# A change to a kernel

A Trainium2 kernel in Tile. Each change is traced through the code before it is run; then its result is given, and at the end why.

## The inputs

From the reference program:

~~~python
D_MODEL = 1024
BATCH = 1
SEQ = 512
DEPTH = 1
CHUNK = 64
N_META = 16
HEAD_DIM = 64
D_RW = D_MODEL // 2
H_RW = D_RW // HEAD_DIM
D_FX = D_MODEL // 2
H_FX = D_FX // HEAD_DIM
LORA_W = 64
LORA_A = 64
LORA_G = 128
D_FF = 4 * D_MODEL
QBLK = 128
C_RW = 3 * D_RW + LORA_W + LORA_A + LORA_G
C_FX = 3 * D_FX + H_FX
C_GATE = 2 * D_MODEL
C_IN = C_RW + C_FX + C_GATE
NORM_EPS = 1e-6
GN_EPS = 64e-5
DECAY_OFFSET = 0.5
kernel_name = "rwkv7_fox_gated_hybrid_trunk"
_drawn_inputs = setup_inputs
def setup_inputs(seed: int = 0) -> dict:
    key = jax.random.key(seed)
    ks = jax.random.split(key, 26)
    nrm = lambda k, shape, s: jax.random.normal(k, shape, jnp.float32) * s
    L = DEPTH
    return {
        "x": nrm(ks[0], (BATCH, SEQ, D_MODEL), 1.0),
        "meta": nrm(ks[1], (N_META, D_MODEL), 1.0),
        "norm_mix": 1.0 + nrm(ks[2], (L, D_MODEL), 0.02),
        "w_in": nrm(ks[3], (L, D_MODEL, C_IN), D_MODEL ** -0.5),
        "b_gate": nrm(ks[4], (L, C_GATE), 0.1),
        "b_f": 1.0 + nrm(ks[5], (L, H_FX), 0.5),
        "tm_mu": jax.random.uniform(ks[6], (L, C_RW), jnp.float32),
        "w0": jax.random.uniform(ks[7], (L, D_RW), jnp.float32, -4.0, 1.0),
        "w_lora_up": nrm(ks[8], (L, LORA_W, D_RW), LORA_W ** -0.5),
        "a0": nrm(ks[9], (L, D_RW), 0.1),
        "a_lora_up": nrm(ks[10], (L, LORA_A, D_RW), LORA_A ** -0.5),
        "g_lora_up": nrm(ks[11], (L, LORA_G, D_RW), LORA_G ** -0.5),
        "k_k": 0.85 + nrm(ks[12], (L, D_RW), 0.05),
        "k_a": 1.0 + nrm(ks[13], (L, D_RW), 0.05),
        "r_k": nrm(ks[14], (L, H_RW, HEAD_DIM), 0.1),
        "lnx_g": 1.0 + nrm(ks[15], (L, D_RW), 0.02),
        "lnx_b": nrm(ks[16], (L, D_RW), 0.02),
        "q_gain": 1.0 + nrm(ks[17], (L, HEAD_DIM), 0.02),
        "k_gain": 1.0 + nrm(ks[18], (L, HEAD_DIM), 0.02),
        "w_out_rw": nrm(ks[19], (L, D_RW, D_MODEL), D_RW ** -0.5),
        "w_out_fx": nrm(ks[20], (L, D_FX, D_MODEL), D_FX ** -0.5),
        "w_o": nrm(ks[21], (L, D_MODEL, D_MODEL), D_MODEL ** -0.5),
        "norm_mlp": 1.0 + nrm(ks[22], (L, D_MODEL), 0.02),
        "w_up": nrm(ks[23], (L, D_MODEL, D_FF), D_MODEL ** -0.5),
        "w_down": nrm(ks[24], (L, D_FF, D_MODEL), D_FF ** -0.5),
    }
def setup_inputs(seed=0):
    import zlib
    import numpy as np
    out = dict(_drawn_inputs(seed))
    spreads = {}
    factors = {'norm_mix': 3.954,
     'b_gate': 3.612,
     'a0': 4.921,
     'k_k': 64.0,
     'k_a': 3.592,
     'lnx_g': 186.686,
     'lnx_b': 196.254,
     'q_gain': 38.164,
     'k_gain': 38.022,
     'norm_mlp': 12.945}
    for name, (base, spread) in spreads.items():
        noise = np.random.default_rng([zlib.crc32(name.encode()), seed]).standard_normal(out[name].shape)
        drawn = base * np.exp(spread * noise) if base else spread * noise
        out[name] = __import__('jax').numpy.asarray(drawn.astype(out[name].dtype))
    for name, factor in factors.items():
        out[name] = (out[name] * factor).astype(out[name].dtype)
    return out
~~~

## The kernel

This version passes the check below. Parts that the changes do not touch are left out, as marked.

~~~python
import bisect
import math
from contextlib import ExitStack, nullcontext
import concourse.bass as bass
import concourse.tile as tile
from concourse import mybir
from concourse._compat import with_exitstack
F32 = mybir.dt.float32
F32R = mybir.dt.float32r
BF16 = mybir.dt.bfloat16
I32 = mybir.dt.int32
AF = mybir.ActivationFunctionType
ALU = mybir.AluOpType
AX = mybir.AxisListType
PSUM = bass.MemoryType.PSUM
DRAM = bass.MemoryType.DRAM
T = 528
NM = 16
S = 512
TP = 576
PADT = TP - T
NCH = 9
HT = T // 2
KB = 8
CDEC = math.exp(-0.5)
SLICES = (4, 4, 4, 4)
FIRST = (0, 4, 8, 12)
C_MU = 0
C_W0 = 14
C_A0 = 18
C_KK = 22
C_KA = 26
C_RK = 30
C_LG = 34
C_LB = 38
C_QG = 42
C_KG = 43
C_BG = 44
C_BF = 60
C_GN = 61
C_FL = 69
N_PAR = C_FL + 64
B_LORA = 0
B_GD = 1
B_PAIR = 2
B_GATE = 2 + 24
def bc(ap, dim, n):
    shape = list(ap.shape)
    shape.insert(dim, n)
    return ap.unsqueeze(dim).to_broadcast(shape)
class Clock:
    SLACK = 0.15
    HOP = 0.15
    RATE = {"DVE": (0.18, 1.06e-3), "Activation": (0.25, 0.85e-3), "Pool": (0.30, 2.1e-3)}
    def __init__(self, nc):
        self.nc = nc
        self.seen = len(nc.cur_bb.bb.instructions)
        self.pe = 0.0
        self.form = None
        self.urgent = False
        self.spans, self.w, self.r, self.free, self.rings = {}, {}, {}, {}, {}
    def last(self, name):
        return max(self.w.get(name, 0.0), self.r.get(name, 0.0))
    def ring(self, tag, n, bufs):
        ring = self.rings.get(tag, [])
        return max([self.last(ring[j]) for j in range(len(ring) - bufs, len(ring) - bufs + n) if 0 <= j < len(ring)] + [0.0])
    def ready(self, *aps):
        return max([self.w.get(a.tensor.name, 0.0) for a in aps] + [0.0])
    def book(self, eng, at, cost):
        sp = self.spans.setdefault(eng, [])
        for j in range(max(bisect.bisect_left(sp, (at, at)) - 1, 0), len(sp)):
            if sp[j][0] - at >= cost or (self.urgent and sp[j][0] > at):
                break
            at = max(at, sp[j][1])
        bisect.insort(sp, (at, at + cost))
        return at
# ... lines 77 to 93 left out
            def cols(a):
                return math.prod(n for _, n in a.ap[1:])
# ... lines 96 to 121 left out
class Turns:
    ROOM = {0: 0.0, 1: 0.8, 2: 1.5, 3: 1.5, 4: 2.5, 8: 0.5}
    def __init__(self, tc, clock):
        self.tc, self.clock, self.streams, self.count = tc, clock, [], 0
    def add(self, rank, stream):
        self.count += 1
        self.streams.append([rank, self.count, stream, None])
        self.streams.sort(key=lambda s: s[:2])
# ... lines 130 to 150 left out
def kernel_body(ctx, tc, ht, x, win, par, cst, gain, lora, wout, wo, wup, wdn, out, dbg=None):
    nc = tc.nc
    dbg = dbg or {}
    mm = nc.tensor.matmul
    act = nc.scalar.activation
    V, G, A = nc.vector, nc.gpsimd, nc.scalar
    def dump(name, ap):
        if name in dbg:
            nc.sync.dma_start(dbg[name], ap)
    cp = ctx.enter_context(tc.tile_pool(name="cp", bufs=1))
    wp = ctx.enter_context(tc.tile_pool(name="wp", bufs=2))
    dr = ctx.enter_context(tc.tile_pool(name="dr", bufs=1, space=DRAM))
    cs = cp.tile([128, 576], F32, name="cs")
    pr = cp.tile([128, N_PAR], F32, name="pr")
    ident, ones_blk, tmask, cmask = (cs[:, 128 * i:128 * i + 128] for i in range(4))
    mask16 = cs[:, 512:]
    pr1 = cp.tile([128, 14], F32, name="pr1")
    prh = cp.tile([128, 4, 4], F32, name="prh")
    qg8 = cp.tile([128, 1], F32, name="qg8")
    eps = cp.tile([128, 1], F32, name="eps")
    even = cp.tile([128, 2], F32, name="even")
    smask = cp.tile([128, NCH, 64], BF16, name="smask")
    def rsqrt(x, pool, tag, shape, iters=3):
        y = pool.tile(shape, F32, name=tag + "y", tag=tag + "y")
        w = pool.tile(shape, F32, name=tag + "w", tag=tag + "w")
        V.tensor_scalar(y.bitcast(I32), x.bitcast(I32), -0.5, float(0x5F3759DF), ALU.mult, ALU.add)
        c = 1.0
        for _ in range(iters):
            V.tensor_tensor(w, x, y, ALU.mult)
            V.tensor_tensor(w, w, y, ALU.mult)
            V.scalar_tensor_tensor(y, w, 3.0 * c * c, y, ALU.subtract, ALU.mult)
            c = -2.0 * c ** 3
        V.tensor_scalar(y, y, 1.0 / c, None, ALU.mult)
        return y
    def load_h(src, low, tag, bufs):
        raw = wp.tile([128, 512], F32, name=tag + "raw", bufs=bufs[0])
        nc.sync.dma_start(raw, src)
        hi = wp.tile([128, 512], F32R, name=tag + "hi", bufs=bufs[1])
        lo = wp.tile([128, 512], F32R, name=tag + "lo", bufs=bufs[2])
        A.copy(hi, raw)
        low.tensor_tensor(lo, raw, hi.bitcast(F32), ALU.subtract)
        return hi, lo
    def load_w(src, low=(V, V)):
        return [load_h(src[:, 512 * j:512 * j + 512], low[j], "w", (4, 4, 4)) for j in range(2)]
    def wk(w, k):
        return [x[:, 128 * (k % 4):128 * (k % 4) + 128] for x in w[k // 4]]
    def after(ins, prev):
        tc.add_manual_dep(ins.ins, prev.ins.name, mybir.DependencyInfo(mybir.DependencyClass.NoSync, mybir.DependencyReason.DATA),
                          reason="one accumulation at a time")
    table = {"tanh": [], "pin": None}
    def tanh(*args, **kw):
        x = act(*args, func=AF.Tanh, **kw)
        table["tanh"].append(x)
        return x
    def pinned(prev):
        if table["tanh"] or table["pin"] is None:
            p = nc.scalar.preload_act_table_set("natural_log_exp_and_others")
            after(p, prev)
            for x in table["tanh"]:
                after(p, x)
            table["tanh"], table["pin"] = [], p
        return table["pin"]
    def split(hi, lo, x):
        A.copy(hi, x)
        V.tensor_tensor(lo, x, hi.bitcast(F32), ALU.subtract)
    def passes(w, x):
        return ((w[0], x[0]), (w[0], x[1]), (w[1], x[0]))
    yp = ctx.enter_context(tc.tile_pool(name="yp", bufs=1))
    gates_d = [dr.tile([128, S], F32, name=f"gd{i}") for i in range(16)]
    quarters = [[wdn[i][256 * c:256 * c + 256] for c in range(8)] for i in range(4)]
    with ExitStack() as st:
        up = st.enter_context(tc.tile_pool(name="up", bufs=1))
        ps = st.enter_context(tc.tile_pool(name="ps", bufs=2, space=PSUM))
        opening = ["pj", "pj", "ch", "py"]
        def ppj(tag):
            return ps.tile([128, 512], F32, name="pj", tag=tag, bufs=2 if tag == "pj" else 1)
        def psm(name="psm"):
            return ps.tile([128, 512], F32, name=name, tag="sm", bufs=4)
        uhi = up.tile([128, KB, T], F32R, name="uhi")
        ulo = up.tile([128, KB, T], F32R, name="ulo")
        U = (uhi, ulo)
        def proj(blk, evac, parts=((0, HT), (HT, T)), w=None):
            w = w or load_w(win[blk], (G, V))
            for a0, a1 in parts:
                po = ppj(opening.pop(0))[:, :a1 - a0]
                n = 0
                for k in range(KB):
                    for a, b in passes(wk(w, k), U):
                        mm(po, a, b[:, k, a0:a1], start=n == 0, stop=n == 23)
                        n += 1
                evac(po, slice(a0, a1))
        SEQ = ((NM, T),)
        rp = st.enter_context(tc.tile_pool(name="rp", bufs=1))
        def tshift(blk, dst):
            tm = rp.tile([128, 1 + T], F32, name="tm")
            V.memset(tm[:, 0:1], 0.0)
            def evac(po, sl):
                act(tm[:, sl.start + 1:sl.stop + 1], po, AF.Copy, scale=pr[:, C_MU + blk:C_MU + blk + 1])
                V.scalar_tensor_tensor(dst[:, sl], po, pr1[:, blk:blk + 1], tm[:, sl], ALU.mult, ALU.add)
            return evac
        V.memset(eps, 1e-6)
        nc.scalar.preload_act_table_set("natural_log_exp_and_others")
        lhi = up.tile([128, 2, T], F32R, name="lhi")
        llo = up.tile([128, 2, T], F32R, name="llo")
        fF = rp.tile([8, T], F32, name="fF", tag="lc")
        fF_d = dr.tile([8, T], F32, name="fF_d")
        f0 = rp.tile([8, T], F32, name="f0", tag="tha")
        f1 = rp.tile([8, T], F32, name="f1", tag="sq")
        lfs = [rp.tile([128, TP], F32, name=f"lf{i}", tag=("okk", "orr")[i]) for i in range(2)]
        lf, gf = (x[:, :T] for x in lfs)
        with tc.tile_pool(name="xp", bufs=2) as xp:
            ones = xp.tile([128, 128], F32, name="ones", bufs=1)
            V.memset(ones, 1.0)
            xt = [yp.tile([128, KB, HT], F32, name=f"xt{t}", tag=("y_rw", "y_fx")[t]) for t in range(2)]
# ... lines 265 to 272 left out
            wf = [xp.tile([128, 64], F32R, name=f"wf{i}", bufs=1) for i in range(2)]
            split(wf[0], wf[1], pr[:, C_FL:])
            rss = []
            for t in range(2):
                tk = slice(HT * t, HT * t + HT)
                for c in range(4):
                    sq = xp.tile([128, 2, HT], F32, name="sq", bufs=3)
# ... lines 280 to 286 left out
                    for k in range(2):
                        mm(pq, ones, sq[:, k, :], start=c + k == 0, stop=c + k == 4)
                pf = psm("pf")[:8, :HT]
                n = 0
                for k in range(KB):
                    for a, b in passes([x[:, 8 * k:8 * k + 8] for x in wf], U):
                        mm(pf, a, b[:, k, tk], start=n == 0, stop=n == 23)
                        n += 1
                rs = xp.tile([128, HT], F32, name="rs")
# ... lines 296 to 302 left out
                def normed_shift(po, sl):
                    V.tensor_tensor(po, po, rss[sl.start // HT], ALU.mult)
                    shift(po, sl)
# ... lines 306 to 319 left out
            for t in range(2):
                tk = slice(HT * t, HT * t + HT)
                for c in range(4):
                    for k in range(2 * c, 2 * c + 2):
                        V.scalar_tensor_tensor(xt[t][:, k, :], xt[t][:, k, :], pr[:, C_GN + k:C_GN + k + 1], rss[t], ALU.mult, ALU.mult)
                    kk = slice(2 * c, 2 * c + 2)
                    A.copy(uhi[:, kk, tk], xt[t][:, kk, :])
                    V.tensor_tensor(ulo[:, kk, tk], xt[t][:, kk, :], uhi[:, kk, tk].bitcast(F32), ALU.subtract)
        y_rw = yp.tile([128, 4, S], F32, name="y_rw")
        y_fx = yp.tile([128, 4, S], F32, name="y_fx")
# ... lines 330 to 342 left out
        fp = st.enter_context(tc.tile_pool(name="fp", bufs=1))
        Tt = rp.tile([128, 2, NCH, 64], F32, name="Tt")
        G.memset(Tt, 0.0)
        ck = Clock(nc)
        turns = Turns(tc, ck)
        hss = [slice(0, 64), slice(64, 128)]
        def banks(n):
            return ck.ring("sm", n, 4)
        chains, lent = [0], []
        def block_bank():
            free = [(ck.ring("pj", 1, 2), 0, "pj")]
            if not chains[0]:
                free += [(ck.ring(tag, 1, 1), 1, tag) for tag in ("ch", "py")]
            return min(free)
        jobs = []
        asked = [0]
        def ask(rank, blk, begin, parts=((0, HT), (HT, T)), need=None):
            ev = Event()
            jobs.append((rank, asked[0], blk, begin, parts, ev, need))
            jobs.sort(key=lambda j: j[:2])
            asked[0] += 1
            return ev
        def fetch(job):
            raws = []
            for j in range(2):
                raw = wp.tile([128, 512], F32, name="wraw", bufs=4)
                nc.sync.dma_start(raw, win[job[2]][:, 512 * j:512 * j + 512])
                raws.append(raw)
            return job, raws
        converted = []
        def convert(job, raws):
            low = V
            converted.append(job)
            w = []
            for raw in raws:
                hi = wp.tile([128, 512], F32R, name="whi", bufs=4)
                lo = wp.tile([128, 512], F32R, name="wlo", bufs=4)
                A.copy(hi, raw)
                low.tensor_tensor(lo, raw, hi.bitcast(F32), ALU.subtract)
                w.append((hi, lo))
            return job, w
        def projections(total):
            fetched, done = None, 0
            while done < total:
# ... lines 387 to 391 left out
                while cur is not None:
# ... lines 393 to 398 left out
                    for a0, a1 in parts:
                        po = None
                        n = 0
                        for k in range(KB):
# ... lines 403 to 408 left out
                            for a, b in passes(wk(w, k), U):
                                mm(po, a, b[:, k, a0:a1], start=n == 0, stop=n == 23)
                                n += 1
                        evac(po, slice(a0, a1))
                        if tag in lent:
                            lent.remove(tag)
                    ev.done = True
                    done += 1
                    cur = nxt
        def gate_job(i):
            def begin():
                def evac(po, sl):
                    gt = fp.tile([128, S], F32, name="gt")
                    act(gt, po, AF.Identity, bias=pr[:, C_BG + i:C_BG + i + 1])
                    A.dma_start(gates_d[i], gt)
                return evac
            return begin
# ... lines 426 to 429 left out
        def fox_features():
            for p in range(4):
# ... lines 432 to 434 left out
                def ask_normed(blk, parts, name, need=None):
                    d = {}
                    def begin():
                        c0 = parts[0][0]
                        d["f"] = f = fp.tile([128, T - c0], F32, name=name, bufs=2)
                        d["sq"] = sq = fp.tile([128, T], F32, name="fsq", tag="fsq", bufs=2)
                        def evac(po, sl):
                            d["s"] = act(sq[:, sl], po, AF.Square)
                            A.copy(f[:, sl.start - c0:sl.stop - c0], po)
                        return evac
                    d["in"] = ask(2, blk, begin, parts, need)
                    return d
                def normed(d, parts, gcol):
# ... lines 448 to 451 left out
                    for a0, a1 in parts:
                        pq = psm("pssq")[:, :a1 - a0]
                        mm(pq, ones_blk, sq[:, a0:a1], start=True, stop=True)
                        pin = pin or pinned(d["s"])
                        after(act(sq[:, a0:a1], pq, AF.Ln, bias=eps, scale=1.0 / 64), pin)
                    c0 = parts[0][0]
                    act(sq[:, c0:], sq[:, c0:], AF.Exp, scale=-0.5)
                    V.scalar_tensor_tensor(f, f, gcol, sq[:, c0:], ALU.mult, ALU.mult)
                    return f
                whole = ((0, HT), (HT, T))
                dq, dk, d = ask_normed(b0, SEQ, "qa", fox_done[p - 2] if p > 1 else None), ask_normed(b0 + 1, whole, "ka"), {}
                q_done = Event()
                def begin():
                    d["v"] = fp.tile([128, T], F32, name="vf", tag="fsq", bufs=2)
                    return lambda po, sl: A.copy(d["v"][:, sl], po)
                v_in = ask(2, b0 + 2, begin, need=q_done)
                q = yield from normed(dq, SEQ, qg8)
                q_done.done = True
                k = yield from normed(dk, whole, pr[:, C_KG:C_KG + 1])
                yield v_in
                vf = d["v"]
                yield lambda: max(ck.ready(vf), banks(2))
                vt = fp.tile([128, 4, 128], F32, name="vt", bufs=2)
                vm = fp.tile([48, 128], F32, name="vm", bufs=2)
                pv = psm("pv")
                for j in range(4):
                    nc.tensor.transpose(pv[:, 128 * j:128 * j + 128], vf[:, NM + 128 * j:NM + 128 * j + 128], ident)
                A.copy(vt.rearrange("p a b -> p (a b)"), pv)
                pvm = psm("pvm")
                nc.tensor.transpose(pvm[:16, :128], vf[:, :NM], ident)
                for e, hs in enumerate(hss):
                    A.copy(vm[32 * e:32 * e + 16, hs], pvm[:16, hs])
                fox_tiles[p] = q, k, vt, vm
                fox_ready[p].done = True
        def attention():
            for p in range(4):
# ... lines 488 to 490 left out
                pT = [fp.tile([128, 10, 128], F32, name=f"pT{e}") for e in range(2)]
                pTm = fp.tile([48, S], F32, name="pTm")
                for e in range(2):
                    nF = fp.tile([128, T], F32, name=f"nF{e}")
                    nc.sync.dma_start(nF, fF_d[2 * p + e:2 * p + e + 1, :].to_broadcast([128, T]))
                    along.append(nF)
                def scored(i):
# ... lines 498 to 501 left out
                    for a, b in parts:
                        for e, hs in enumerate(hss):
                            sc = psm("psc")[:, :b - a]
                            mm(sc, q[hs, 128 * i:128 * i + 128], k[hs, a:b], start=True, stop=True)
                            scs[e].append((sc, a, b))
                    pes = []
                    for e in range(2):
                        pe = fp.tile([128, T], F32, name="pe", bufs=2)
                        nm = fp.tile([128, 2], F32, name="nm", bufs=3)
                        least = 3e38
                        for x, (sc, a, b) in enumerate(scs[e]):
                            if b == n:
                                V.tensor_tensor(sc[:, b - a - 128:], sc[:, b - a - 128:], cmask, ALU.add)
                            V.tensor_tensor_reduce(pe[:, a:b], sc, along[e][:, a:b], -1.0, least, ALU.add, ALU.min, nm[:, x:x + 1])
                            least = nm[:, x:x + 1]
                        rsum = fp.tile([128, 1], F32, name="rsum", bufs=3)
# ... lines 518 to 522 left out
                def turned(i, pes):
                    for e in range(2):
# ... lines 525 to 527 left out
                        ptm = pt[:16, 384:] if i < 3 else psm("ppm")[:16, :128]
                        nc.tensor.transpose(ptm, pe[:, :NM], ident)
                        for j in range(i + 1):
                            nc.tensor.transpose(pt[:, 128 * j:128 * j + 128], pe[:, NM + 128 * j:NM + 128 * j + 128], ident)
                        pt = pt.rearrange("p (a b) -> p a b", b=128)
                        n = min(i + 1, 3)
                        V.tensor_copy(pT[e][:, i:i + 3 * n - 2:3, :], pt[:, :n, :])
                        A.copy(pTm[m, 128 * i:128 * i + 128], ptm)
                        if i == 3:
                            A.copy(pT[e][:, 7, :], pt[:, 3, :])
                def mixed():
                    yield lambda: max(ck.ready(vt, vm, pTm, *pT), banks(1))
                    py = psm("py")
                    for e, hs in enumerate(hss):
                        mm(py[hs], vm[32 * e:32 * e + 16, hs], pTm[32 * e:32 * e + 16, :], start=True, stop=False)
                    for j, at in enumerate((0, 4, 8, 7)):
                        for e, hs in enumerate(hss):
                            mm(py[hs, 128 * j:], vt[:, j, hs], pT[e][:, at:at + 4 - j, :].rearrange("p a b -> p (a b)"), start=False, stop=j == 3)
                        if j == 0:
                            yield lambda: 0.0
                    A.copy(y_fx[:, p, :], py)
                pes = yield from scored(0)
                for i in range(4):
# ... lines 551 to 554 left out
                yield from mixed()
                fox_done[p].done = True
        def v9(t):
            return t.rearrange("p (a b) -> p a b", b=64)
        def pad(t):
            G.memset(t[:, :PADT], 0.0)
            return t[:, PADT:]
        lora_line = [(0, 0), (1, 0), (2, 0), (0, 1), (1, 1), (3, 0), (2, 1), (3, 1)]
        lora_raws = {}
        def fetch_lora():
            if lora_line:
                p, part = lora_line.pop(0)
                raw = rp.tile([128, 128], F32, name="lraw", bufs=2)
                nc.sync.dma_start(raw, lora[p][:, 128 * part:128 * part + 128])
                lora_raws[p, part] = raw
        fetch_lora()
        fetch_lora()
        def load_lora(p, part, bufs):
            raw = lora_raws.pop((p, part))
            lw = [wp.tile([128, 128], F32R, name=f"lw{part}{i}", bufs=bufs) for i in range(2)]
            split(lw[0], lw[1], raw)
            fetch_lora()
            return lw
        normalised = [[Event(), Event()] for g in range(2)]
        class Pair:
            def __init__(self, p):
                self.p, self.b0 = p, B_PAIR + 6 * p + 3
            def col(self, base):
                return pr[:, base + self.p:base + self.p + 1]
            def ask_block(self, name, i, bufs=1, need=None):
                def begin():
                    t = rp.tile([128, TP], F32, name=name, bufs=bufs)
                    setattr(self, name, t)
                    return tshift(3 * self.p + i, pad(t))
                return ask(1, self.b0 + i, begin, need=need)
            def ask_keys(self, need=None):
                self.k_in = self.ask_block("okk", 0, need=need)
                self.r_in = self.ask_block("orr", 1, need=need)
            def ask_values(self, need=None):
                self.v_in = self.ask_block("ov", 2, 2, need=need)
            def decay(self):
                p = self.p
                lw = load_lora(p, 0, 1)
                self.sg = sg = rp.tile([128, TP], F32, name="sg")
                self.tha = rp.tile([128, TP], F32, name="tha")
                dst = [pad(sg), pad(self.tha)]
                for a0, a1 in ((0, HT), (HT, T)):
                    yield lambda: max(ck.ready(*lw), banks(2))
                    pos = [psm("pup")[:, :HT] for i in range(2)]
                    for n, (wi, xi) in enumerate(((0, 0), (0, 1), (1, 0))):
                        for po, hs in zip(pos, hss):
                            mm(po, lw[wi][hs], (lhi, llo)[xi][hs, 0, a0:a1], start=n == 0, stop=n == 2)
                    for i in range(2):
                        tanh(dst[i][:, a0:a1], pos[i], bias=prh[:, i, p:p + 1], scale=0.5)
                V.tensor_scalar(dst[0], dst[0], 0.5, 0.5, ALU.mult, ALU.add)
                self.lc = lc = rp.tile([128, TP], F32, name="lc")
                V.tensor_tensor_scan(lc, smask.rearrange("p a b -> p (a b)"), sg, 0.0, ALU.mult, ALU.add)
                self.P = P = rp.tile([128, NCH, 64], F32, name="P")
                act(P.rearrange("p a b -> p (a b)"), lc, AF.Exp, scale=-CDEC)
                act(lc, lc, AF.Exp, scale=CDEC)
                self.pend = rp.tile([128, NCH], F32, name="pend", bufs=4)
                V.tensor_copy(self.pend, P[:, :, 63])
            def keys(self):
                p = self.p
                okr, thr, kp, pinv = self.okk[:, PADT:], self.tha[:, PADT:], self.sg, v9(self.lc)
                self.sq = sq = rp.tile([128, TP], F32, name="sq")
                s_ = act(sq[:, :T], okr, AF.Square, scale=self.col(C_KK))
                yield lambda: max(ck.ready(sq), banks(2))
                for hc in (slice(0, HT), slice(HT, T)):
                    pq = psm("pkk")[:, :HT]
                    mm(pq, ones_blk, sq[:, hc], start=True, stop=True)
                    V.tensor_scalar(sq[:, hc], pq, 1e-24, None, ALU.max)
                pin = pinned(s_)
                after(act(sq[:, :T], sq[:, :T], AF.Ln), pin)
                act(sq[:, :T], sq[:, :T], AF.Exp, scale=-0.5)
                V.tensor_scalar(kp[:, PADT:], thr, prh[:, 2, p:p + 1], prh[:, 3, p:p + 1], ALU.mult, ALU.add)
                V.tensor_tensor(kp[:, PADT:], kp[:, PADT:], okr, ALU.mult)
                V.scalar_tensor_tensor(okr, okr, self.col(C_KK), sq[:, :T], ALU.mult, ALU.mult)
                kkn, kp3, tha3 = v9(self.okk), v9(kp), v9(self.tha)
                self.BK = BK = rp.tile([128, NCH, 2, 64], F32, name="BK", tag="BK")
                self.KT = KT = rp.tile([128, NCH, 2, 64], F32, name="KT", tag="KT")
                V.scalar_tensor_tensor(KT[:, :, 1, :], kkn, 0.5, pinv, ALU.mult, ALU.mult)
                V.scalar_tensor_tensor(BK[:, :, 0, :], tha3, 1.0, KT[:, :, 1, :], ALU.add, ALU.mult)
                G.tensor_tensor(BK[:, :, 1, :], kp3, pinv, ALU.mult)
                last = self.P[:, :, 63:64]
                G.tensor_tensor(KT[hss[0]], BK[hss[0]], last[hss[0]].unsqueeze(2).to_broadcast([64, NCH, 2, 64]), ALU.mult)
                for row in range(2):
                    G.tensor_tensor(KT[hss[1], :, 1 - row, :], BK[hss[1], :, row, :], last[hss[1]].to_broadcast([64, NCH, 64]), ALU.mult)
            def rows(self):
                kkn, r3, P = v9(self.okk), v9(self.orr), self.P
                self.L = l0, l1 = [rp.tile([128, NCH, 128], F32, name=f"L{e}", bufs=2) for e in range(2)]
                V.scalar_tensor_tensor(l0[:, :, 1:64], kkn[:, :, 1:64], -1.0, P[:, :, 0:63], ALU.mult, ALU.mult)
                V.tensor_scalar(l0[:, :, 0:1], kkn[:, :, 0:1], -1.0, None, ALU.mult)
                A.copy(l1[hss[1], :, :64], l0[hss[1], :, :64])
                V.tensor_tensor(l0[:, :, 64:128], r3, P, ALU.mult)
                A.copy(l1[hss[1], :, 64:], l0[hss[1], :, 64:])
                G.tensor_tensor(self.sq[:, :S], self.orr[:, 64:], self.sg[:, 64:], ALU.mult)
            def bonus(self):
                rkb = rp.tile([128, 128], F32, name="rkb", tag="yT")
                V.tensor_scalar(rkb, ones_blk, self.col(C_RK), None, ALU.mult)
                yield lambda: max(ck.ready(rkb, self.sq), banks(1))
                bp = psm("pbn")
                mm(bp, rkb, self.sq[:, :S], start=True, stop=True)
                self.bv = bv = rp.tile([128, S], F32, name="bv", bufs=2)
                V.tensor_tensor(bv, bp, self.ov[:, 64:], ALU.mult)
                act(bv, bv, AF.Identity, bias=self.col(C_LB))
            def scores(self):
                BK, L, KT = self.BK, self.L, self.KT
                self.bkT = bkT = rp.tile([128, NCH, 128], F32, name="bkT", bufs=2)
                self.Bm = Bm = rp.tile([128, NCH, 128], F32, name="Bm", bufs=2)
                for c0 in range(0, NCH, 3):
                    yield lambda: max(ck.ready(BK, *L) if c0 == 0 else 0.0, banks(2))
                    sb, sk = [psm("psr").rearrange("p (a b) -> p a b", b=128) for e in range(2)]
                    for j in range(3):
                        for sp, row, turn in ((sb, 0, 1), (sk, 1, -1)):
                            for (e, hs), os in zip(enumerate(hss), hss[::turn]):
                                mm(sp[os, j, :], BK[hs, c0 + j, row, :], L[e][hs, c0 + j, :], start=True, stop=True)
                    V.tensor_tensor(Bm[:, c0:c0 + 3, :], sb[:, :3, :], bc(tmask, 1, 3), ALU.mult)
                    for e, os in enumerate(hss[::-1]):
                        V.tensor_tensor(L[e][os, c0:c0 + 3, :], sk[os, :3, :], bc(tmask[os], 1, 3), ALU.mult)
                    yield lambda: max(ck.ready(KT), banks(1))
                    pb = psm("pbt").rearrange("p (a b) -> p a b", b=128)
                    for c in range(c0, c0 + 3):
                        nc.tensor.transpose(pb[:, c - c0, :], KT[:, c, :, :].rearrange("p a b -> p (a b)"), ident)
                    A.copy(bkT[:, c0:c0 + 3, :], pb[:, :3, :])
        def inverse(g, Bms, late):
            n2 = 2 * NCH
            low = [(slice(64 * e, 64 * e + 32), slice(64 * e + 32, 64 * e + 64)) for e in range(2)]
            Ain = rp.tile([128, 32, 32], F32, name="Ain", tag="Ain")
            G.memset(Ain[:, :, n2:], 0.0)
            AX_ = [rp.tile([128, 1152], F32, name=f"AX{i}", tag=("BK", "KT")[i]) for i in range(2)]
            At, X = (AX_[i][:, :1024].rearrange("p (a b) -> p a b", b=32) for i in range(2))
            G.memset(X, 0.0)
            G.memset(AX_[1][:, 0:1024:33], 1.0)
            for pr_ in range(2):
                dst = Ain[:, :, NCH * pr_:NCH * pr_ + NCH].rearrange("p t n -> p n t")
                V.tensor_scalar(dst, Bms[pr_][:, :, :32], even[:, 0:1], None, ALU.mult)
                V.scalar_tensor_tensor(dst, Bms[pr_][:, :, 32:64], even[:, 1:2], dst, ALU.mult, ALU.add)
            V.transpose(At, Ain)
            def blocks16(i):
                two = AX_[i][:, :1056].rearrange("p (b x) -> p b x", b=2)[:, :, :512]
                return two.rearrange("p b (t i) -> p b t i", i=32)[:, :, :16, :16]
            At2, X2 = blocks16(0), blocks16(1)
            tmp = rp.tile([128, 256], F32, name="tmp", tag="yT")
            for s in range(15):
                m, w = 15 - s, s + 1
                t3 = tmp[:, :2 * m * w].rearrange("p (b t j) -> p b t j", b=2, j=w)
                V.tensor_tensor(t3, At2[:, :, s + 1:, s:s + 1].to_broadcast([128, 2, m, w]), bc(X2[:, :, s, :w], 2, m), ALU.mult)
                V.tensor_tensor(X2[:, :, s + 1:, :w], X2[:, :, s + 1:, :w], t3, ALU.add)
            TT = rp.tile([128, 32, 32], F32, name="TT", tag="Ain")
            V.transpose(TT, X)
            V.transpose(At, X.rearrange("p t j -> p j t"))
            Tt2 = Tt.rearrange("p a b c -> p (a b) c")
            Dn, W2 = (AX_[i].rearrange("p (a b) -> p a b", b=64) for i in (1, 0))
            for dst, src in ((Tt2, TT), (Dn, At)):
                for odd in range(2):
                    V.tensor_scalar(dst[:, :, 32 * odd:32 * odd + 32], src[:, :, :n2].rearrange("p t n -> p n t"), even[:, odd:odd + 1], None, ALU.mult)
            def six(name, b0, lhs, rhs):
                ps_ = psm(name)[:, :384].rearrange("p (a b) -> p a b", b=64)
                for n in range(b0, b0 + 6):
                    for hs in hss:
                        mm(ps_[hs, n - b0, :], lhs(n)[hs], rhs(n)[hs], start=True, stop=True)
                return ps_
            for b0 in range(0, n2, 6):
                yield lambda: max(ck.ready(Dn), banks(1))
                p1 = six("pw", b0, lambda n: Bms[n // NCH][:, n % NCH, :64], lambda n: Dn[:, n, :])
                V.tensor_tensor(W2[:, b0:b0 + 6, :], p1, bc(mask16, 1, 6), ALU.mult)
            for b0 in range(0, n2, 6):
# ... lines 723 to 727 left out
            W = rp.tile([128, n2, 32], F32, name="W", tag="orr")
            chains[0] += 1
            late()
            yield lambda: max(ck.ready(Dn, Tt2), banks(2))
            pws = [psm("pw")[:, :NCH * 32].rearrange("p (a b) -> p a b", b=32) for pr_ in range(2)]
            for pr_ in range(2):
                for c in range(NCH):
                    for r0, r1 in low:
                        mm(pws[pr_][r1, c, :], Bms[pr_][r0, c, 32:64], Dn[r0, NCH * pr_ + c, :32], start=True, stop=True)
                for r0, r1 in low:
                    A.copy(W[r1, NCH * pr_:NCH * pr_ + NCH], pws[pr_][r1])
            yield lambda: max(ck.ready(W), banks(2))
            pws = [psm("pw2")[:, :NCH * 32].rearrange("p (a b) -> p a b", b=32) for pr_ in range(2)]
            for pr_ in range(2):
                for c in range(NCH):
                    for r0, r1 in low:
                        mm(pws[pr_][r0, c, :], W[r1, NCH * pr_ + c, :], Tt[r1, pr_, c, 32:64], start=True, stop=True)
                for r0, r1 in low:
                    A.copy(Tt[r0, pr_, :, 32:64], pws[pr_][r0])
        def chain(g, prs):
            y = y_rw[:, 2 * g:2 * g + 2, :].rearrange("p a (b c) -> p a b c", c=64)
            lws = [load_lora(2 * g + pr_, 1, 2) for pr_ in range(2)]
            def ppy(name):
                return ps.tile([128, 512], F32, name=name, tag="py", bufs=1)
            def new_uv(c):
                uv = rp.tile([128, 2, 2, 2, 64], F32, name="uv", bufs=2)
                pv = ppy("pvt").rearrange("p (a b) -> p a b", b=128)
                for pr_ in range(2):
                    nc.tensor.transpose(pv[:64, pr_, :], prs[pr_].ov[:, 64 * c:64 * c + 64], ident)
                for e in range(2):
                    A.copy(uv[hss[1 - e], :, e, :, :], bc(pv[:64, :2, 64 * e:64 * e + 64], 1, 2))
                return uv
            yield lambda: math.inf if lent else max(ck.ready(Tt, prs[1].bkT), ck.ring("py", 1, 1))
            uv = new_uv(0)
            for e, hs in enumerate(hss):
                V.memset(uv[hs, 1, e, :, :], 0.0)
            for c in range(NCH):
                yield lambda: max(ck.ready(uv), ck.ring("ch", 1, 1) if c == 0 else 0.0)
                ch = ps.tile([128, 512], F32, name="pch", tag="ch", bufs=1)[:, :384].rearrange("p (a b c) -> p a b c", b=2, c=64)
                for pr_ in range(2):
                    for e, hs in enumerate(hss):
                        mm(ch[hs, 0, pr_, :], prs[pr_].L[e][:, c, :64], uv[:, 1, e, pr_, :], start=True, stop=True)
                Rs = rp.tile([128, 2, 64], F32, name="Rs")
                V.tensor_copy(Rs, ch[:, 0])
                yield lambda: ck.ready(Rs)
                for pr_ in range(2):
                    for hs in hss:
                        mm(ch[hs, 1, pr_, :], Tt[hs, pr_, c, :], Rs[hs, pr_], start=True, stop=True)
                for e, hs in enumerate(hss):
                    V.tensor_copy(uv[hs, 0, e], ch[hs, 1])
                if c < NCH - 1:
                    nxt = new_uv(c + 1)
                    if c == NCH - 2:
                        values_read[g].done = True
                    SP = rp.tile([128, 2, 64], F32, name="SP")
                    for e, hs in enumerate(hss):
                        for pr_ in range(2):
                            act(SP[hs, pr_], uv[hs, 1, e, pr_], AF.Copy, scale=prs[pr_].pend[hs, c:c + 1])
                yield lambda: max(ck.ready(uv), ck.ring("py", 1, 1))
                if c < NCH - 1:
                    for pr_ in range(2):
                        for e, hs in enumerate(hss):
                            mm(ch[hs, 2, pr_, :], prs[pr_].bkT[:, c, 64 * e:64 * e + 64], uv[:, 0, e, pr_, :], start=True, stop=True)
                    for e, hs in enumerate(hss):
                        V.tensor_tensor(nxt[hs, 1, e], ch[hs, 2], SP[hs], ALU.add)
                if c > 0:
                    py = v9(ppy("pyy"))
                    for pr_ in range(2):
                        for e, hs in enumerate(hss):
                            mm(py[hs, pr_, :], prs[pr_].L[e][:, c, 64:128], uv[:, 1, e, pr_, :], start=pr_ == 0, stop=False)
                    for pr_ in range(2):
                        for e, hs in enumerate(hss):
                            mm(py[hs, pr_, :], prs[pr_].Bm[hs, c, 64:128], uv[hs, 0, e, pr_, :], start=False, stop=pr_ == 1)
                    A.copy(y[:, :, c - 1, :], py[:, :2, :])
                if c in (4, 8):
                    turns.add(4, group_norm(g, y[:, :, c - 4:c, :], c - 4, prs, lws))
                if c < NCH - 1:
                    uv = nxt
            chained[g].done = True
            chains[0] -= 1
        def group_norm(g, y, c0, prs, lws):
            st1 = rp.tile([128, 2, 4], F32, name="st1")
# ... lines 810 to 812 left out
            ysq = rp.tile([128, 2, 4, 64], F32, name="ysq", tag="Ain")
            act(ysq, y, AF.Square)
            st2 = rp.tile([128, 2, 4], F32, name="st2")
# ... lines 816 to 819 left out
            for pr_ in range(2):
                p = 2 * g + pr_
                yield lambda: max(ck.ready(y_rw), banks(2))
                yT = rp.tile([128, 4, 64], F32, name="yT", bufs=1)
                pt = psm("pyt").rearrange("p (a b) -> p a b", b=128)
                for i in range(4):
                    nc.tensor.transpose(pt[:64, i, :], y[:, pr_, i, :], ident)
                for e, hs in enumerate(hss):
                    A.copy(yT[hs], pt[:64, :, 64 * e:64 * e + 64])
                yf = yT.rearrange("p a b -> p (a b)")
                V.scalar_tensor_tensor(yf, yf, pr[:, C_LG + p:C_LG + p + 1], prs[pr_].bv[:, 64 * c0:64 * c0 + 256], ALU.mult, ALU.add)
                po = psm("pg")[:, :256]
                for n, (a, b) in enumerate(passes(lws[pr_], [x[:, 1, NM + 64 * c0:NM + 64 * c0 + 256] for x in (lhi, llo)])):
                    mm(po, a, b, start=n == 0, stop=n == 2)
                V.tensor_tensor(y_rw[:, p, 64 * c0:64 * c0 + 256], yf, po, ALU.mult)
            normalised[g][c0 // 4].done = True
        inverted = [Event() for g in range(2)]
        values_read = [Event() for g in range(2)]
        chained = [Event() for g in range(2)]
        def recurrent():
# ... lines 840 to 843 left out
            for g in range(2):
                prs = pairs[2 * g:2 * g + 2]
                for j, q in enumerate(prs):
                    yield q.k_in
                    yield from q.keys()
# ... lines 849 to 855 left out
                    q.rows()
                    done.done = True
                    yield from q.scores()
                    if j == 0:
# ... lines 860 to 864 left out
                yield from inverse(g, [q.Bm for q in prs], (lambda: pairs[2].ask_keys(inverted[0])) if g == 0 else lambda: None)
                inverted[g].done = True
                turns.add(0, chain(g, prs))
                if g == 0:
# ... lines 869 to 881 left out
    hp = ctx.enter_context(tc.tile_pool(name="hp", bufs=1))
    hres = hp.tile([128, 4, 1024], F32, name="hres")
    yhi = hp.tile([128, KB, S], F32R, name="yhi", tag="zhi")
    ylo = hp.tile([128, KB, S], F32R, name="ylo", tag="zlo")
    ps = ctx.enter_context(tc.tile_pool(name="ps2", bufs=4, space=PSUM))
    def ppo():
        return ps.tile([128, 512], F32, name="po")
    def ppd():
        return ps.tile([128, 512], F32, name="pd")
    with ExitStack() as st:
        mp = st.enter_context(tc.tile_pool(name="mp", bufs=1))
        ahead = [load_w(wout[0])]
        for j, src in enumerate((y_rw, y_fx)):
            for k in range(4):
                split(yhi[:, 4 * j + k, :], ylo[:, 4 * j + k, :], src[:, k, :])
        mhi = mp.tile([128, KB, S], F32R, name="mhi")
        mlo = mp.tile([128, KB, S], F32R, name="mlo")
        table["pin"] = None
        for m in range(KB):
            w = ahead.pop() if ahead else load_w(wout[m])
            pp = []
            for br in range(2):
                g = mp.tile([128, S], F32, name=f"gl{br}", bufs=2)
# ... lines 905 to 908 left out
                for k in range(4 * br, 4 * br + 4):
                    for a, b in passes(wk(w, k), (yhi, ylo)):
                        mm(po, a, b[:, k, :], start=n == 0, stop=n == 11)
                        n += 1
                V.scalar_tensor_tensor(g, g, 1.0, po, ALU.add, ALU.mult)
# ... lines 914 to 917 left out
        M = (mhi, mlo)
        wohi = mp.tile([128, KB, 512], F32R, name="wohi")
        wolo = mp.tile([128, KB, 512], F32R, name="wolo")
        gB = mp.tile([128, 1024], F32, name="gB2")
        nc.sync.dma_start(gB, gain.to_broadcast([128, 1024]))
        for i in range(4):
            nc.sync.dma_start(hres[:, i, :], x[128 * i:128 * i + 128, :])
        zhi = hp.tile([128, KB, S], F32R, name="zhi", tag="zhi")
        zlo = hp.tile([128, KB, S], F32R, name="zlo", tag="zlo")
        pin = pinned(merged)
        early = []
        for j in range(2):
            we = yp.tile([128, 2, 2, 512], F32R, name=f"we{j}", tag=("y_rw", "y_fx")[j])
            for x in range(2):
                raw = wp.tile([128, 512], F32, name="wraw", bufs=4)
# ... lines 933 to 936 left out
        for b2 in range(4):
            w = load_w(wo[0, b2])
            for i, b1 in [(i, b1) for b1 in range(2) for i in range(4)] if b2 < 3 else [(i, b1) for i in range(4) for b1 in range(2)]:
                k = 2 * b2 + b1
                for n, (a, b) in enumerate(passes(M, w[b1])):
                    mm(pd[i], a[:, k, 128 * i:128 * i + 128], b, start=k == 0 and n == 0, stop=k == 7 and n == 2)
        for k in range(KB):
            raw = wp.tile([128, 512], F32, name="wraw", bufs=4)
            nc.sync.dma_start(raw, wo[1, k // 2][:, 512 * (k % 2):512 * (k % 2) + 512])
            split(wohi[:, k, :], wolo[:, k, :], raw)
        ssb = mp.tile([128, 4], F32, name="ssb")
        for i in range(4):
            hr = hres[:, i, :512]
            V.tensor_tensor(hr, hr, pd[i], ALU.add)
            xt = mp.tile([128, 1024], F32, name="xt2", bufs=2)
            act(xt[:, :512], hr, AF.Square, accum_out=ssb[:, i:i + 1])
            V.tensor_scalar(ssb[:, i:i + 1], ssb[:, i:i + 1], 1.0 / 1024, 1e-6, ALU.mult, ALU.add)
        for i in range(4):
            po = ppo()
            n = 0
            for k in range(KB):
                for a, b in passes(M, (wohi, wolo)):
                    mm(po, a[:, k, 128 * i:128 * i + 128], b[:, k, :], start=n == 0, stop=n == 23)
                    n += 1
            hr = hres[:, i, :]
            V.tensor_tensor(hr[:, 512:], hr[:, 512:], po, ALU.add)
            xt = mp.tile([128, 1024], F32, name="xt2", bufs=2)
            ss = mp.tile([128, 1], F32, name="ss2", bufs=2)
# ... lines 965 to 969 left out
            for j in range(2):
# ... lines 971 to 973 left out
                for k in range(4):
                    nc.tensor.transpose(pt[:, k, :], xt[:, 512 * j + 128 * k:512 * j + 128 * k + 128], ident)
                A.copy(zhi[:, kk, tk], pt)
                V.tensor_tensor(zlo[:, kk, tk], pt, zhi[:, kk, tk].bitcast(F32), ALU.subtract)
        dump("hres", hres.rearrange("p a b -> p (a b)"))
    Z = (zhi, zlo)
    with ExitStack() as st:
        dp = st.enter_context(tc.tile_pool(name="dp", bufs=1))
        def up_part(w, po, t0, t1):
            n = 0
            for k in range(KB):
                for a, b in passes(wk(w, k), Z):
                    mm(po[:, t0:t1], a, b[:, k, t0:t1], start=n == 0, stop=n == 23)
                    n += 1
        def up_evac(po, out, by_act):
            r = dp.tile([128, 512], F32, name="r", bufs=2)
            act(r, po, AF.Relu)
            r = r.rearrange("p (a b) -> p a b", b=256)
            if by_act:
                act(out, r, AF.Square)
            else:
                V.scalar_tensor_tensor(out, po.rearrange("p (a b) -> p a b", b=256), 0.0, r, ALU.max, ALU.mult)
        def left_factors(fhi, flo, j, R):
            def halves(a, b):
                A.copy(fhi[:, j, a:b], R[:, a:b])
                V.tensor_tensor(flo[:, j, a:b], R[:, a:b], fhi[:, j, a:b].bitcast(F32), ALU.subtract)
            halves(0, 3)
            a11, a12, s1, s2, s4 = (R[:, i, :] for i in (A11, A12, S1, S2, S4))
            V.tensor_tensor(R[:, S3:S1 + 1, :], R[:, 0:3:2, :], bc(R[:, 7, :], 1, 2), ALU.subtract)
            V.tensor_tensor(s2, a11, s1, ALU.add)
            V.tensor_tensor(s4, s2, a12, ALU.subtract)
            halves(3, 7)
        A11, A12, A22, S3, S1, S2, S4 = range(7)
        B11, B12, B22, B21, T1, T2, T3, T4 = range(8)
        FACTORS = (A11, B11), (A12, B21), (A22, T4), (S2, T2), (S3, T3), (S1, T1), (S4, B22)
        AHEAD = 2
        line = [(right, p0, j) for p0, n_pairs in zip(FIRST, SLICES) for _, right in FACTORS for j in range(n_pairs)]
        ready = []
        sums = {}
        def quarter(right, pair, pool=dp, name="traw", bufs=3, queue=nc.sync):
            raw = pool.tile([128, 512], F32, name=name, bufs=bufs)
            queue.dma_start(raw, quarters[right][pair // 2][128 * (pair % 2):128 * (pair % 2) + 128])
            return raw
        def factor_sums(p0, j):
            pair = p0 + j
            eng, queue = (V, G) if p0 == 0 else (G, nc.sync)
            b11, b12, b22, b21 = (quarter(x, pair, queue=queue) for x in (B11, B12, B22, B21))
            for x, c, d in (T1, b11, b12), (T3, b12, b22), (T2, T1, b22), (T4, T2, b21):
                t = dp.tile([128, 512], F32, name=f"t{x}{j}")
                eng.tensor_tensor(t, sums[c, pair] if c in (T1, T2) else c, d, ALU.add)
                sums[x, pair] = t
        def right_factor(right, pair):
            return sums[right, pair] if (right, pair) in sums else quarter(right, pair, wp, "wraw", 4)
        def fill(n):
            while line and len(ready) < n:
                right, p, j = line.pop(0)
                raw = right_factor(right, p + j)
                hi = wp.tile([128, 512], F32R, name="whi", bufs=4)
                lo = wp.tile([128, 512], F32R, name="wlo", bufs=4)
                split(hi, lo, raw)
                ready.append((hi, lo))
        hr = [[hres[:, 2 * a:2 * a + 2, 512 * b:512 * b + 512] for b in range(2)] for a in range(2)]
        v1, v5 = (dp.tile([128, 2, 512], F32, name=name) for name in ("v1", "v5"))
        x6, x7 = ([ppd() for i in range(2)] for _ in range(2))
        later = []
        def soon(*jobs):
            later.extend(jobs)
        for p0, n_pairs in zip(FIRST, SLICES):
            fhi = dp.tile([128, max(SLICES), 7, 256], F32R, name="fhi")
            flo = dp.tile([128, max(SLICES), 7, 256], F32R, name="flo")
            blocks = list(range(2 * p0, 2 * (p0 + n_pairs)))
            held, R = [], None
            if p0 == 0:
                ws, pos = early + [load_w(wup[2])], [ppo() for i in range(3)]
                for w, po in zip(ws, pos):
                    up_part(w, po, 0, 256)
                held = list(zip(ws, pos))
            for n, b_ in enumerate(blocks):
                if held:
# ... lines 1053 to 1060 left out
                if n % 2 == 0:
                    R = yp.tile([128, 8, 256], F32, name="R", tag=("y_rw", "y_fx")[n // 2 % 2])
                    up_evac(po, R[:, 0:8:7, :], p0 == 0)
                else:
                    up_evac(po, R[:, 1:3, :], p0 == 0)
                    left_factors(fhi, flo, n // 2, R)
                    factor_sums(p0, n // 2)
            first, last = p0 == 0, p0 + n_pairs == 16
            def product(x, left, start, stop, end=False):
                for j in range(n_pairs):
# ... lines 1071 to 1081 left out
                    for i, k, u in order:
                        for n, (a, c) in enumerate(passes((fhi, flo), u)):
                            mm(x[i], a[:, k, left, 128 * i:128 * i + 128], c, start=start and k == 0 and n == 0,
                               stop=stop and k == n_pairs - 1 and n == 2)
            def own(left, end=False):
                x = [ppo() for i in range(2)]
                product(x, left, True, True, end)
                return x
            def gathered(v, left):
                for i, x in enumerate(own(left)):
                    if first:
                        A.copy(v[:, i], x)
                    else:
                        V.tensor_tensor(v[:, i], v[:, i], x, ALU.add)
            def add(a, b, i, x, op):
                h = hr[a][b][:, i]
                V.tensor_tensor(h, h, x, op)
            def store(a, b, i):
                r0 = 256 * a + 128 * i
                nc.sync.dma_start(out[r0:r0 + 128, 512 * b:512 * b + 512], hr[a][b][:, i])
            def added(a, b, left, op, end=False):
                for i, x in enumerate(own(left, end)):
                    add(a, b, i, x, op)
                    if end:
                        store(a, b, i)
# ... lines 1107 to 1134 left out
    def blocks(w):
        n = w.shape[1] // 128
        return w.reshape(8, 128, n, 128).transpose(2, 1, 0, 3).reshape(n, 128, 1024)
# ... lines 1138 to 1181 left out
def kernel(**inputs):
# ... lines 1183 to 1188 left out
    for name, a in packed.items():
        a = np.ascontiguousarray(a)
        arrays[f"in_{name}"] = a
        args.append(nc.dram_tensor(f"in_{name}", a.shape, mybir.dt.from_np(a.dtype), kind="ExternalInput").ap())
    out = nc.dram_tensor("out_0", (S, 1024), F32, kind="ExternalOutput").ap()
# ... lines 1194 to 1198 left out
~~~

## The check

Each version is built for the chip and then run in the instruction-level simulator with its race detector on. The run must end, and the outputs must be finite and agree with the reference within bounds. A version can fail by a data race, a semaphore race, a deadlock, NaN or inf, wrong values, a read of memory that it has not written, or a refusal by the build. The simulator fills memory that was never written with NaN and refuses most reads of bytes that still belong to an earlier tile. Tile gives a tile its slot at its first write; tiles of one tag take their slots in the order in which the code first writes them, while other ready work may be reordered; a deadlock over slots is found when the kernel is built. The race detector takes semaphore waits and drains, with what follows from them, as order. Queue order serves between TensorE's matmuls and transposes, except in the row-tile case below; on another engine it does not order a compute instruction's write after an earlier compute instruction's read, whatever the distance. It also counts as data races, when nothing orders them, two engines on one PSUM bank and 32-partition quadrant, reads included; two matmuls from different row tiles of one tiling mode into one bank and quadrant; and two Pool instructions in which different Q7 cores both read or both write the same 16 partitions, the cores being counted from each operand's start partition. A wait on an engine's compute instruction covers its earlier compute instructions. Most reads of SBUF or PSUM bytes last written under another tensor's name are refused, padding included.

## Change 1, to the kernel above

~~~diff
--- before.py
+++ after.py
@@ -636,10 +636,7 @@
                 V.scalar_tensor_tensor(KT[:, :, 1, :], kkn, 0.5, pinv, ALU.mult, ALU.mult)
                 V.scalar_tensor_tensor(BK[:, :, 0, :], tha3, 1.0, KT[:, :, 1, :], ALU.add, ALU.mult)
                 G.tensor_tensor(BK[:, :, 1, :], kp3, pinv, ALU.mult)
-                last = self.P[:, :, 63:64]
-                G.tensor_tensor(KT[hss[0]], BK[hss[0]], last[hss[0]].unsqueeze(2).to_broadcast([64, NCH, 2, 64]), ALU.mult)
-                for row in range(2):
-                    G.tensor_tensor(KT[hss[1], :, 1 - row, :], BK[hss[1], :, row, :], last[hss[1]].to_broadcast([64, NCH, 64]), ALU.mult)
+                V.tensor_tensor(KT, BK, self.P[:, :, 63:64].unsqueeze(2).to_broadcast([128, NCH, 2, 64]), ALU.mult)
             def rows(self):
                 kkn, r3, P = v9(self.okk), v9(self.orr), self.P
                 self.L = l0, l1 = [rp.tile([128, NCH, 128], F32, name=f"L{e}", bufs=2) for e in range(2)]
@@ -676,7 +673,9 @@
                     pb = psm("pbt").rearrange("p (a b) -> p a b", b=128)
                     for c in range(c0, c0 + 3):
                         nc.tensor.transpose(pb[:, c - c0, :], KT[:, c, :, :].rearrange("p a b -> p (a b)"), ident)
-                    A.copy(bkT[:, c0:c0 + 3, :], pb[:, :3, :])
+                    A.copy(bkT[:, c0:c0 + 3, :64], pb[:, :3, :64])
+                    for hs, os in zip(hss, hss[::-1]):
+                        A.copy(bkT[hs, c0:c0 + 3, 64:], pb[os, :3, 64:])
         def inverse(g, Bms, late):
             n2 = 2 * NCH
             low = [(slice(64 * e, 64 * e + 32), slice(64 * e + 32, 64 * e + 64)) for e in range(2)]
~~~

### Trace

1. Hunks.
- Hunk 1, `keys`: three Pool instructions writing `KT` (tag "KT", [128, 9, 2, 64] fp32) are replaced by one VectorE `tensor_tensor` over 128 partitions, reading `BK` (tag "BK") and `P[:, :, 63:64]`. The swap of the two rows on partitions 64..127 goes.
- Hunk 2, `scores`: one ScalarE copy `pb` (PSUM, tag "sm") → `bkT` ([128, 9, 128], bufs 2) becomes three: columns 0..63 straight, columns 64..127 with partition halves exchanged.

2. Old layout. Write B = `BK[:, :, 0, :]`·last and K = `BK[:, :, 1, :]`·last. Partitions 0..63 (head 0): KT row 0 = B, row 1 = K. Partitions 64..127 (head 1): `KT[hss[1], :, 1 - row, :]` gives row 0 = K, row 1 = B. The transpose of `KT[:, c]` viewed as "p (a b)" yields pb[64a + b, c − c0, p] = KT[p, c, a, b]. So old bkT: columns 0..63 hold B on partitions 0..63, K on 64..127; columns 64..127 hold K on partitions 0..63, B on 64..127.

3. New layout. KT row 0 = B, row 1 = K on all partitions, so pb has B on partitions 0..63 and K on 64..127 in every column. Does the copy rebuild step 2? `bkT[:, c0:c0+3, :64] ← pb[:, :3, :64]` gives head 0: B low, K high. `zip(hss, hss[::-1])` yields (0:64, 64:128) then (64:128, 0:64). First: `bkT[0:64, .., 64:] ← pb[64:128, :3, 64:]`, which is K of head 1. Second: `bkT[64:128, .., 64:] ← pb[0:64, :3, 64:]`, which is B of head 1. Both equal step 2, element for element.

4. Against the consumer. `mm(ch[hs, 2, pr_, :], bkT[:, c, 64e:64e+64], uv[:, 0, e, pr_, :])` contracts over partitions. `uv[hss[1 - e], :, e]` holds v and `uv[hs, 0, e]` holds U. For e = 0: U on 0..63 meets B, v on 64..127 meets K. For e = 1: v on 0..63 meets K, U on 64..127 meets B. The pairing is right for both heads.

5. Loop and coverage. c0 = 0, 3, 6 give chunks 0..2, 3..5, 6..8. In each trip the transposes write `pb[:, 0..2, :]`, 384 of 512 columns, all 128 partitions. The copies read slots `:3` only; slot 3 is untouched. Written in bkT per trip: 128 × 3 × 64 + 2 × (64 × 3 × 64) = 128 × 3 × 128 elements. All nine chunks are full before `chain` reads c = 0..7.

6. First writers for the new VectorE instruction. `BK` row 0 comes from the VectorE `scalar_tensor_tensor`, row 1 from `G.tensor_tensor(BK[:, :, 1, :], kp3, pinv, ...)`, both over 128 partitions and all 64 columns of each chunk. `P` is written whole by `act(P..., lc, AF.Exp, scale=-CDEC)` in `decay`. These are the very bytes the two removed halves read together.

7. Order around it. It overwrites `KT[:, :, 1, :]`, which the `BK[:, :, 0, :]` instruction read as scratch on the same engine. Queue order would not cover that write after read. The new instruction also reads `BK` row 0, the output of that reader, so Tile's read-after-write wait on it orders the overwrite as well. The read of row 1 waits on the Pool instruction. The transposes now wait on VectorE in place of Pool.

8. Waits lost with the removed Pool block: its reads of `BK` and `P`, its writes of `KT`. The next users of these tags, `AX_[0]`/`AX_[1]` in `inverse` and the next pair's `P`, `BK`, `KT`, get their slots after releases that now include the VectorE instruction. No tile is added, and within `keys` and `scores` the order of first writes per tag is as before: `KT` is still first written by the scratch line, `bkT` in trip c0 = 0. Parts of `recurrent` and `run` are left out and are not assumed.

9. Legality. VectorE: out and both inputs are fp32 SBUF, all starting at partition 0, so the quadrant hang condition of the Trainium skill, "VectorE: DVE Perf Modes", is not met. The broadcast is [128, 9, 1] → unsqueeze(2) → [128, 9, 1, 1] → [128, 9, 2, 64]: three free dims, matching `KT`. ScalarE may read PSUM; the shifted copies start at partition 0 or 64, cover 64 partitions, and take partitions from dim 0. The same 64→0 shift pattern on PSUM input appears reversed in `A.copy(yT[hs], pt[:64, ...])`; the input starting at 64 appears in `A.copy(W[r1...], pws[pr_][r1])`. This combination, input at 64 with output at 0, is the one form not printed elsewhere.

10. PSUM bank. `pb` has one writer engine, TensorE, and one reader engine, ScalarE. Each copy reads slots 0..2 and so waits for all three transposes. The three copies write disjoint regions of `bkT`, and reads by one engine do not collide.

11. Weighing. Values match the old layout, coverage is complete, ordering is closed in steps 7 and 10. The riskiest new access is `A.copy(bkT[0:64, .., 64:], pb[64:128, :3, 64:])`; its data is fixed by the full 128-partition transpose line above it. The version should pass, with a small residual risk from the builder or the altered schedule.

Verdict before the run: it passes the check (chance of passing: 90 in 100).

### Result

The version passed the check. It also gave the right result on a Trainium2 chip.

## Why change 1 passed

A near version failed with a data race:

~~~text
PsumBankConflict: PSUM bank conflict (core 0): PE WRITE(pbt_802) and the earlier PE WRITE(pbt_802) both use PSUM bank 0, partitions 64-95, and nothing orders them: the earlier instruction is PE instruction #335 and engine PE is only synchronized with PE instructions through #305. PSUM collision: two Tensor Engine matmuls from different row tiles (stationary operands at SBUF partitions 64 and 0, tiling mode 64x64) write the same PSUM bank quadrant (partitions 64-127 and 64-127) without ordering. The PE array runs different row tiles of one tiling mode concurrently; on trn2 this is NRT error 1004 (PSUM_COLLISION) at 4 or more fp32 columns per matmul and silently wrong sums at 1-2 columns.
[cut]
~~~

From that version to this one:

~~~diff
--- before.py
+++ after.py
@@ -673,7 +673,8 @@
                     pb = psm("pbt").rearrange("p (a b) -> p a b", b=128)
                     for c in range(c0, c0 + 3):
-                        for (e, hs), row in zip(2 * list(enumerate(hss)), (0, 0, 1, 1)):
-                            mm(pb[hss[row ^ e], c - c0, hs], KT[hs, c, row, :], ident[hs, hs], start=True, stop=True)
-                    A.copy(bkT[:, c0:c0 + 3, :], pb[:, :3, :])
+                        nc.tensor.transpose(pb[:, c - c0, :], KT[:, c, :, :].rearrange("p a b -> p (a b)"), ident)
+                    A.copy(bkT[:, c0:c0 + 3, :64], pb[:, :3, :64])
+                    for hs, os in zip(hss, hss[::-1]):
+                        A.copy(bkT[hs, c0:c0 + 3, 64:], pb[os, :3, 64:])
         def inverse(g, Bms, late):
             n2 = 2 * NCH
~~~

Without the row swap in `KT`, head 1's B and K halves must change partitions somewhere before `chain` pairs `bkT` with `uv`. Where that swap is done decides the case.

The near version did it on TensorE: `mm(pb[hss[row ^ e], c - c0, hs], KT[hs, c, row, :], ident[hs, hs], ...)`. Per chunk, (e, row) runs (0,0), (1,0), (0,1), (1,1). The second matmul has its stationary operand at partition 64, the third at partition 0, and both write `pb` partitions 64..127: a pair of the kind that the message reports. The rule is in the message and in the Trainium skill, "PSUM — Partial Sum Buffer": different row tiles may not use one bank at once, and software must order them. The passing kernel's `mm(sp[os, j, :], BK[hs, ...], ...)` is safe because within one bank each row tile keeps its own partition half.

This version keeps `nc.tensor.transpose(pb[:, c - c0, :], KT[:, c, :, :]...)`, one 128-partition instruction per chunk with no row tiles, so queue order serves. The swap moves to ScalarE, the bank's single reader: `A.copy(bkT[hs, c0:c0 + 3, 64:], pb[os, :3, 64:])` puts K of head 1 on partitions 0..63 and B on 64..127, the old layout.

The trace in hindsight. Steps 3 and 10 decided it: the copies rebuild the old `bkT`, and `pb` has one writer and one reader engine. Step 10 did not state that the transposes are untiled, the property the near version lost.

Step 9 is false in "the input starting at 64 appears in `A.copy(W[r1...], pws[pr_][r1])`": by `low`, `r1` is 32..63 or 96..127. A printed copy whose PSUM input starts at 64 is `A.copy(Tt[r0, pr_, :, 32:64], pws[pr_][r0])`, where `r0` is 0..31 or 64..95. The slip does not touch the verdict.

Step 9 leaned on similar printed copies for the PSUM read at partition 64 written at partition 0; the build, the simulator and the chip run settle that form. Step 8 left `recurrent` and `run` unseen; the build found no slot deadlock.

To carry over. When a swap of partition halves is moved between engines, list for each TensorE write into the PSUM tile its stationary start partition, its tiling mode and its output partitions: two row tiles of one tiling mode must not write one bank and quadrant unordered. Then rebuild the layout element by element against the consuming matmul.
